# A change to a kernel

A Trainium2 kernel in Tile. Each change is traced through the code before it is run; then its result is given, and at the end why.

## The inputs

From the reference program:

~~~python
D_MODEL = 1024
BATCH = 1
SEQ = 512
DEPTH = 2
HEAD_DIM = 64
N_HEADS_MOBA = 4
N_HEADS_FOX = 4
N_HEADS_MLA = 4
N_HEADS_DIL = 4
W_MOBA = N_HEADS_MOBA * HEAD_DIM
W_FOX = N_HEADS_FOX * HEAD_DIM
W_DIL = N_HEADS_DIL * HEAD_DIM
MOBA_BLOCK = 256
MOBA_TOPK = 3
MOBA_Q_CHUNK = 64
Q_BLOCK = 128
MLA_Q_RANK = 192
MLA_KV_RANK = 128
MLA_NOPE_DIM = 64
MLA_ROPE_DIM = 32
MLA_V_DIM = 64
MLA_Q_UP = N_HEADS_MLA * (MLA_NOPE_DIM + MLA_ROPE_DIM)
MLA_KV_UP = N_HEADS_MLA * (MLA_NOPE_DIM + MLA_V_DIM)
W_MLA = N_HEADS_MLA * MLA_V_DIM
DILATED_CONFIGS = ((128, 1), (512, 4), (2048, 16))
ROPE_THETA = 10000.0
RMS_EPS = 1e-6
D_FF = -(-8 * D_MODEL // (3 * 256)) * 256
IN_SIZES = (3 * W_MOBA, 3 * W_FOX, N_HEADS_FOX, MLA_Q_RANK, MLA_KV_RANK, MLA_ROPE_DIM, 3 * W_DIL)
D_IN = 3 * W_MOBA + 3 * W_FOX + N_HEADS_FOX + MLA_Q_RANK + MLA_KV_RANK + MLA_ROPE_DIM + 3 * W_DIL
MIX_WIDTH = W_MOBA + W_FOX + W_MLA + W_DIL
kernel_name = "hybrid_parallel_heads_decoder"
def setup_inputs(seed: int = 0) -> dict:
    key = jax.random.key(seed)
    ks = jax.random.split(key, 16)
    f32 = jnp.float32
    def nrm(k, shape, fan_in):
        return jax.random.normal(k, shape, f32) * (fan_in ** -0.5)
    def gain(k, dim):
        return 1.0 + 0.02 * jax.random.normal(k, (DEPTH, dim), f32)
    x = jax.random.normal(ks[0], (BATCH, SEQ, D_MODEL), f32)
    positions = jnp.broadcast_to(jnp.arange(SEQ, dtype=jnp.int32)[None, :], (BATCH, SEQ))
    return {
        "x": x,
        "positions": positions,
        "w_in": nrm(ks[1], (DEPTH, D_MODEL, D_IN), D_MODEL),
        "b_forget": 0.1 * jax.random.normal(ks[2], (DEPTH, N_HEADS_FOX), f32),
        "g_mla_q": gain(ks[3], MLA_Q_RANK),
        "w_mla_q_up": nrm(ks[4], (DEPTH, MLA_Q_RANK, MLA_Q_UP), MLA_Q_RANK),
        "g_mla_kv": gain(ks[5], MLA_KV_RANK),
        "w_mla_kv_up": nrm(ks[6], (DEPTH, MLA_KV_RANK, MLA_KV_UP), MLA_KV_RANK),
        "w_out": nrm(ks[7], (DEPTH, MIX_WIDTH, D_MODEL), MIX_WIDTH),
        "g_pre_mix": gain(ks[8], D_MODEL),
        "g_post_mix": gain(ks[9], D_MODEL),
        "w_gate": nrm(ks[10], (DEPTH, D_MODEL, D_FF), D_MODEL),
        "w_up": nrm(ks[11], (DEPTH, D_MODEL, D_FF), D_MODEL),
        "w_down": nrm(ks[12], (DEPTH, D_FF, D_MODEL), D_FF),
        "g_pre_ffn": gain(ks[13], D_MODEL),
        "g_post_ffn": gain(ks[14], D_MODEL),
    }
def setup_inputs(seed=0):
    import zlib
    import numpy as np
    out = dict(_drawn_inputs(seed))
    spreads = {}
    factors = {'g_mla_q': 8.0, 'g_mla_kv': 7.451, 'g_post_ffn': 3.47, 'b_forget': 6.057}
    for name, (base, spread) in spreads.items():
        noise = np.random.default_rng([zlib.crc32(name.encode()), seed]).standard_normal(out[name].shape)
        drawn = base * np.exp(spread * noise) if base else spread * noise
        out[name] = __import__('jax').numpy.asarray(drawn.astype(out[name].dtype))
    for name, factor in factors.items():
        out[name] = (out[name] * factor).astype(out[name].dtype)
    return out
~~~

## The kernel

This version passes the check below. Parts that the changes do not touch are left out, as marked.

~~~python
import math
import numpy as np
import concourse.bass as bass
import concourse.tile as tile
from concourse import mybir
from concourse._compat import with_exitstack
F32 = mybir.dt.float32
F32R = mybir.dt.float32r
I32 = mybir.dt.int32
AF = mybir.ActivationFunctionType
ALU = mybir.AluOpType
PSUM = bass.MemoryType.PSUM
P = 128
S = 512
NT = S // P
D = 1024
KD = D // P
FF = 2816
KF = FF // P
EPS = 1e-6
NEG = -1e30
C_MOBA, C_FOX, C_LAT, C_DIL = 0, 768, 1536, 1892
N_LAT = 356
NR, NTMP, NPART, WRAW, WSPL = 12, 4, 2, 5, 6
NKL = 2
PRW = P * NT * (NT + 1) // 2
SHARE_MIX, SHARE_HEADS, SHARE_FFN = 4, 10, 2
L_CQ, L_CKV, L_KR = 4, 196, 324
K_ID, K_TRI, K_CAUSAL, K_DIL, K_SGN, K_FQ, K_FR = 0, 128, 256, 768, 1280, 1281, 1282
K_SEL = K_FR + 16
K_ROW = K_SEL + 4
K_ALL = K_ROW + 4
def _constants():
# ... lines 34 to 36 left out
    c[:, K_TRI:K_TRI + P] = p[:, None] <= p[None, :]
    d = p[:, None] - np.arange(S)[None, :] + (S - P)
    c[:, K_CAUSAL:K_CAUSAL + S] = np.where(d >= 0, 0.0, NEG)
    m = (d <= 128).astype(int) + (d % 4 == 0) + (d % 16 == 0)
    c[:, K_DIL:K_DIL + S] = np.where((d >= 0) & (m > 0), np.log(np.maximum(m, 1)), NEG)
    c[:, K_SGN] = np.where(p % 64 < 32, -1.0, 1.0)
    c[:, K_FQ] = (10000.0 ** (-(p % 32) / 32.0)).astype(np.float32)
    c[:, K_FR:K_FR + 16] = (10000.0 ** (-np.arange(16) / 16.0)).astype(np.float32)
    r = np.arange(16)
    for o in (0, 32):
        c[o + r, K_SEL + r % 4] = 1.0
        c[o + r, K_ROW + r // 4] = -1.0
    return c
def _two_pi_parts():
    parts, rest = [], 2.0 * math.pi
    for _ in range(3):
        e = math.floor(math.log2(rest)) - 7
        v = math.floor(rest / 2.0 ** e) * 2.0 ** e
        parts.append(v)
        rest -= v
    parts.append(float(np.float32(rest)))
    return parts
def f32(ap):
    return ap.bitcast(F32)
@with_exitstack
def decoder(ctx, tc, x, positions, w_in, b_forget, g_mla_q, w_mla_q_up, g_mla_kv, w_mla_kv_up,
            w_out, g_pre_mix, g_post_mix, w_gate, w_up, w_down, g_pre_ffn, g_post_ffn, consts, out):
    nc = tc.nc
    depth = w_in.shape[0]
    keep = ctx.enter_context(tc.tile_pool(name="keep", bufs=1))
    wp = ctx.enter_context(tc.tile_pool(name="wp", bufs=1))
    small = ctx.enter_context(tc.tile_pool(name="small", bufs=8))
    ps_mm = ctx.enter_context(tc.tile_pool(name="ps_mm", bufs=3, space=PSUM))
    ps_s = ctx.enter_context(tc.tile_pool(name="ps_s", bufs=2, space=PSUM))
    ps_t = ctx.enter_context(tc.tile_pool(name="ps_t", bufs=2, space=PSUM))
    ps_o = ctx.enter_context(tc.tile_pool(name="ps_o", bufs=1, space=PSUM))
    def bank(pool, name):
        return pool.tile([P, 512], F32, name=name, tag=pool.name)
    scratch = ctx.enter_context(tc.tile_pool(name="scratch", bufs=1, space=bass.MemoryType.DRAM))
    x_mid = [scratch.tile([S, D], F32, name=f"x_mid{l}") for l in range(depth - 1)]
    def R(dt, name):
        return keep.tile([P, 512], dt, name=name, tag="ring", bufs=NR)
    def T(dt, name):
        return keep.tile([P, 512], dt, name=name, tag="temp", bufs=NTMP)
    def H(name):
        return keep.tile([P, 512], F32, name=name, tag="part", bufs=NPART)
    def slot(tag, dt, name):
        n = 6 if tag == "E" else 4
        return keep.tile([P, n, 512], dt, name=name, tag="slot" + tag)[:, 0:4, :]
    def load_x(l, t):
        xt = [R(F32, "xt") for _ in range(2)]
        src = x[0] if l == 0 else x_mid[l - 1]
        for c in range(2):
            nc.sync.dma_start(xt[c], src[t * P:(t + 1) * P, 512 * c:512 * c + 512])
        return xt
    cst = keep.tile([P, K_ALL], F32, name="cst")
    x0 = load_x(0, 0)
    nc.scalar.dma_start(cst[:, K_ID:K_TRI], consts[:, K_ID:K_TRI])
    ident = cst[:, K_ID:K_ID + P]
    tri = cst[:, K_TRI:K_TRI + P]
    ones = keep.tile([P, P], F32, name="ones")
    nc.vector.memset(ones, 1.0)
    warm = small.tile([P, 1], F32, name="warm", tag="warm", bufs=1)
    nc.scalar.activation(warm, ones[:, 0:1], AF.Square)
    mhalf = keep.tile([P, 2], F32, name="mhalf")
    nc.vector.memset(mhalf, -0.5)
    cosT = keep.tile([P, S], F32, name="cosT")
    sinT = keep.tile([P, S], F32, name="sinT")
    cosN = keep.tile([P, NT, 16], F32, name="cosN")
    sinN = keep.tile([P, NT, 16], F32, name="sinN")
    ptb = [keep.tile([P, 512], F32R, name=f"ptb{i}") for i in range(2)]
    for z in ptb:
        nc.vector.memset(f32(z[:, 0:P]), 0.0)
    klz = [[keep.tile([P, 512], F32R, name=f"klz{i}{j}") for j in range(NKL)] for i in range(2)]
    klz_turn = [0]
    for i in range(2):
        for z in klz[i]:
            nc.gpsimd.memset(f32(z[64 - 64 * i:128 - 64 * i]), 0.0)
    cpad = keep.tile([P, P], F32, name="cpad")
    nc.gpsimd.memset(cpad, 0.0)
    sel = keep.tile([P, 4], F32R, name="sel")
    def gain(src, l, queue=nc.scalar):
        g = [R(F32, "gain") for _ in range(2)]
        for c in range(2):
            queue.dma_start(g[c], src[l:l + 1, 512 * c:512 * c + 512].broadcast_to([P, 512]))
        return g
    chunk_no = [0]
    pool_share = [SHARE_MIX]
    def weights(src, shape, into=None):
        raw = wp.tile([P] + shape, F32, name="wraw", tag="wraw", bufs=WRAW)
        if into is None:
            hi = wp.tile([P] + shape, F32R, name="whi", tag="whi", bufs=WSPL)
            lo = wp.tile([P] + shape, F32R, name="wlo", tag="wlo", bufs=WSPL)
        else:
            hi, lo = into
        nc.sync.dma_start(raw, src)
        nc.scalar.copy(hi, raw)
        chunk_no[0] += 1
        if pool_share[0] and chunk_no[0] % pool_share[0] == 0:
            nc.gpsimd.tensor_tensor(lo, raw, f32(hi), op=ALU.subtract)
        else:
            nc.vector.tensor_tensor(lo, raw, f32(hi), op=ALU.subtract)
        return hi, lo
    def weights_twice(src, shape):
        raw = wp.tile([P] + shape, F32, name="wraw", tag="wraw", bufs=WRAW)
        hi = wp.tile([P] + shape, F32R, name="whi", tag="whi", bufs=WSPL)
        lo = wp.tile([P] + shape, F32R, name="wlo", tag="wlo", bufs=WSPL)
        for i in range(2):
            nc.sync.dma_start(raw[64 * i:64 * i + 64], src)
        nc.scalar.copy(hi, raw)
        nc.vector.tensor_tensor(lo[0:64], raw[0:64], f32(hi[0:64]), op=ALU.subtract)
        nc.gpsimd.memset(f32(lo[64:128]), 0.0)
        return hi, lo
    def w_cols(l, c0, n, k0, kn):
        return w_in[l, k0 * P:(k0 + kn) * P, c0:c0 + n].rearrange("(k p) c -> p k c", p=P)
    def weights_v(l, c0, i):
        return weights(w_cols(l, c0, 256, 2 * i, 2), [2, 256])
    last_mm = [None]
    def mm3(ps, a_hi, a_lo, b_hi, b_lo, start, stop):
        nc.tensor.matmul(ps, a_hi, b_hi, start=start, stop=False)
        nc.tensor.matmul(ps, a_hi, b_lo, start=False, stop=False)
        last_mm[0] = nc.tensor.matmul(ps, a_lo, b_hi, start=False, stop=stop)
    def pre_norm(t, xt, g, h):
        hn, r = norm_stats(xt)
        norm_scale(xt, g, hn, r)
        return norm_turn(t, norm_transpose(hn), h)
    def norm_stats(xt):
        ss = small.tile([P, 2], F32, name="ss", tag="ss")
        hn = [T(F32, "hn") for _ in range(2)]
        for j in range(2):
            square_mean(hn[j], xt[j], ss[:, j:j + 1])
        return hn, row_rstd(ss)
    def norm_scale(xt, g, hn, r):
        for j in range(2):
            nc.vector.scalar_tensor_tensor(hn[j], xt[j], r, g[j], op0=ALU.mult, op1=ALU.mult)
        return hn
    def norm_transpose(hn):
        pts = []
        for j in range(2):
            pt = bank(ps_t, "hnT")
            for k in range(4):
                nc.tensor.transpose(pt[:, k * P:(k + 1) * P], hn[j][:, k * P:(k + 1) * P], ident)
            pts.append(pt)
        return pts
    def norm_turn(t, pts, h):
        for j in range(2):
            v = pts[j].rearrange("p (k t) -> p k t", k=4)
            hi, lo = [h[i][j][:, :, t * P:(t + 1) * P] for i in range(2)]
            last = nc.scalar.copy(hi, v), nc.vector.tensor_tensor(lo, v, f32(hi), op=ALU.subtract)
        return last
    def square_mean(junk, src, ss):
        nc.scalar.activation(junk, src, AF.Square, scale=D ** -0.5, accum_out=ss)
    def row_rstd(ss):
        r = small.tile([P, 1], F32, name="rstd", tag="rstd")
        nc.gpsimd.tensor_scalar(r, ss[:, 0:1], ss[:, 1:2], EPS, op0=ALU.add, op1=ALU.add)
        nc.gpsimd.tensor_tensor(r, r, mhalf[:, 0:1], op=ALU.pow)
        return r
    def rope_tables():
        pos = T(F32, "pos")
        posn = small.tile([P, NT], F32, name="posn", tag="posn", bufs=1)
        posi = T(I32, "posi")
        posni = small.tile([P, NT], I32, name="posni", tag="posni", bufs=1)
        nc.scalar.dma_start(posi, positions[0:1, :].broadcast_to([P, S]))
        nc.scalar.dma_start(posni, positions.rearrange("o (t p) -> p (o t)", p=P))
        nc.vector.tensor_copy(pos, posi)
        nc.vector.tensor_copy(posn, posni)
        nc.vector.tensor_scalar(pos, pos, cst[:, K_FQ:K_FQ + 1], None, op0=ALU.mult)
        angn = small.tile([P, NT * 16], F32, name="angn", tag="angn", bufs=1)
        for t in range(NT):
            nc.vector.tensor_scalar(angn[:, 16 * t:16 * (t + 1)], cst[:, K_FR:K_FR + 16], posn[:, t:t + 1], None, op0=ALU.mult)
        kn = small.tile([P, NT * 16], F32, name="kn", tag="kn", bufs=1)
        magic = 1.5 * 2.0 ** 23
        pi = 3.1415925
        for ang, k, ct, st in ((angn, kn, cosN.rearrange("p t j -> p (t j)"), sinN.rearrange("p t j -> p (t j)")),
                               (pos, f32(posi), cosT, sinT)):
            nc.vector.tensor_scalar(k, ang, 1.0 / (2.0 * math.pi), magic, op0=ALU.mult, op1=ALU.add)
            nc.vector.tensor_scalar(k, k, magic, None, op0=ALU.subtract)
            for c in _two_pi_parts():
                nc.vector.scalar_tensor_tensor(ang, k, -c, ang, op0=ALU.mult, op1=ALU.add)
            nc.vector.tensor_scalar(ang, ang, pi, -pi, op0=ALU.min, op1=ALU.max)
            nc.vector.tensor_scalar(k, ang, -1.0, None, op0=ALU.mult)
            nc.vector.tensor_tensor(k, k, ang, op=ALU.max)
            nc.vector.tensor_scalar(k, k, -1.0, math.pi / 2.0, op0=ALU.mult, op1=ALU.add)
            nc.scalar.activation(ct, k, AF.Sin)
            nc.scalar.activation(st, ang, AF.Sin)
        nc.vector.tensor_scalar(sinT, sinT, cst[:, K_SGN:K_SGN + 1], None, op0=ALU.mult)
    def mixing(l, h_in, in_slots, out_slots, w_first):
        def hh(k, ts=slice(0, S)):
            return h_in[0][k // 4][:, k % 4, ts]
        def hl(k, ts=slice(0, S)):
            return h_in[1][k // 4][:, k % 4, ts]
        mix = {}
        def proj_v(c0, tag):
            w = []
            vt = new_v(tag)
            def fetch():
                w.extend(w_first if w_first and c0 == C_FOX + 512 else [weights_v(l, c0, i) for i in range(4)])
            def step(t):
                ps = bank(ps_mm, "ps_v")
                ts = slice(t * P, (t + 1) * P)
                for k in range(KD):
                    hi, lo = w[k // 2]
                    mm3(ps[:, 0:256], hh(k, ts), hl(k, ts), hi[:, k % 2, :], lo[:, k % 2, :], k == 0, k == KD - 1)
                    yield 0.33
                put_v(vt, t, ps[:, 0:256].rearrange("p (a b d) -> p a b d", a=2, b=2))
            return vt, [(None if t else fetch, lambda t=t: step(t), 2.6) for t in range(NT)]
        def new_v(tag):
            return slot(tag, F32R, "v").rearrange("p t (c d) -> p t c d", d=64)
        def put_v(vt, t, src):
            v = vt[:, t].rearrange("p (a c) d -> p a c d", a=2)
            hi, lo = v[:, :, 0:4:3, :], v[:, :, 1:3, :]
            nc.scalar.copy(hi, src)
            nc.vector.tensor_tensor(lo, src, f32(hi), op=ALU.subtract)
        def fetch_T(c0):
            return [weights(w_cols(l, c0, P, 4 * i, 4), [4, P]) for i in range(2)]
        def proj_T(w):
            ps = bank(ps_mm, "ps_qk")
            for i in range(2):
                hi, lo = w[i]
                for j in range(4):
                    k = 4 * i + j
                    mm3(ps, hi[:, j, :], lo[:, j, :], hh(k), hl(k), k == 0, k == KD - 1)
                    yield 0.65
            return ps
        def rope(ps, scale):
            a = T(F32, "rope_a")
            b = T(F32, "rope_b")
            nc.scalar.mul(a, ps, scale)
            for i in range(4):
                o = i ^ 1
                nc.scalar.dma_start(b[32 * o:32 * o + 32, :], a[32 * i:32 * i + 32, :])
            nc.vector.tensor_tensor(a, a, cosT, op=ALU.mult)
            nc.gpsimd.tensor_tensor(b, b, sinT, op=ALU.mult)
            nc.vector.tensor_tensor(a, a, b, op=ALU.add)
            return a
        def q_pair(src, scale):
            r = []
            for i in range(2):
                q = R(F32R, "q_stk")
                own, oth = slice(64 * i, 64 * i + 64), slice(64 - 64 * i, 128 - 64 * i)
                nc.scalar.mul(q[own], src[own], scale)
                nc.vector.scalar_tensor_tensor(q[oth], src[own], scale, f32(q[own]), op0=ALU.mult, op1=ALU.subtract)
                r.append(q)
            return r
        def k_pair(src):
            r = []
            turn = klz_turn[0] % NKL
            klz_turn[0] += 1
            for i in range(2):
                kh = R(F32R, "kh_stk")
                kl = klz[i][turn]
                own, oth = slice(64 * i, 64 * i + 64), slice(64 - 64 * i, 128 - 64 * i)
                nc.scalar.copy(kh[own], src[own])
                nc.scalar.copy(kh[oth], src[own])
                nc.vector.tensor_tensor(kl[own], src[own], f32(kh[own]), op=ALU.subtract)
                r.append((kh, kl))
            return r
        def proj_qk(c0, rotary):
            passes = {}
            q = {}
            w = {}
            def fetch(j):
                w[j] = fetch_T(c0 + P * (2 * (j % 2) + j // 2))
            def step_q(i):
                ps = yield from proj_T(w[2 * i])
                q[i] = q_pair(rope(ps, 0.125), 1.0) if rotary else q_pair(ps, 0.125)
            def step_k(i):
                ps = yield from proj_T(w[2 * i + 1])
                for j, (kh, kl) in enumerate(k_pair(rope(ps, 1.0) if rotary else ps)):
                    passes[2 * i + j] = [(q[i][j], kh), (q[i][j], kl)]
            return passes, [(lambda j=j: fetch(j), lambda j=j: (step_k if j % 2 else step_q)(j // 2), 5.2) for j in range(4)]
        units_done = [0]
        half_mix = {}
        fox_add = {}
        def attention(e0, tag, passes, vt, bias, spans, outer, more=None):
            units = [(h, sp) for sp in spans for h in range(4)] if outer else [(h, sp) for h in range(4) for sp in spans]
            return [(attend(e0, tag, h, sp[0], sp[1], passes, vt, bias, more), sum(sp) * (sp[1] - sp[0]) + sp[1], lambda h=h: h in passes)
                    for h, sp in units]
        def run(steps):
            for fetch, go, _ in steps:
                if fetch:
                    fetch()
                for _ in go():
                    pass
        def weave(parts):
            steps = [st for _, fill in parts for st in fill]
            def stream():
                for fetch, go, _ in steps:
                    if fetch:
                        fetch()
                    yield from go()
            work = stream()
            owed = [0.0]
            def spend(cost):
                owed[0] += cost
                while owed[0] > 0:
                    got = next(work, None)
                    if got is None:
                        owed[0] = 0.0
                        return
                    owed[0] -= got
            plan = []
            for units, fill in parts:
                rate = sum(f[2] for f in fill) / sum(u[1] for u in units)
                plan += [(gen, rate * weight, ready) for gen, weight, ready in units]
            def begin(i):
                while not plan[i][2]():
                    owed[0] -= next(work)
                next(plan[i][0])
            begin(0)
            for i, (gen, cost, _) in enumerate(plan):
                if i + 1 < len(plan):
                    begin(i + 1)
                for _ in gen:
                    spend(cost / 2)
            spend(1e9)
        def attend(e0, tag, h, qa, qb, passes, vt, bias, more):
            neg = small.tile([P, NT], F32, name="neg", tag="neg", bufs=3)
            e = e0 + h // 2
            nq = qb - qa
            den = small.tile([P, nq], F32, name="den", tag="den", bufs=4)
            pr = keep.tile([P, PRW], F32, name="pr", tag="pr", bufs=2)
            offs = {}
            off = 0
            for qt in range(qa, qb):
                nk = (qt + 1) * P
                ps = bank(ps_s, "ps_s")
                w = max(256, nk)
                terms = passes[h] + ([more[h]] if more else [])
                n = len(terms)
                for i, (a, b) in enumerate(terms):
                    nc.tensor.matmul(ps[:, 0:w], a if a.shape[-1] == P else a[:, qt * P:(qt + 1) * P], b[:, 0:w],
                                     start=i == 0, stop=i == n - 1)
                p = pr[:, off:off + nk]
                nc.vector.tensor_tensor_reduce(p, ps[:, 0:nk], bias(h, qt, p), scale=-1.0, scalar=3e38,
                                               op0=ALU.add, op1=ALU.min, accum_out=neg[:, qt:qt + 1])
                nc.scalar.activation(p, p, AF.Exp, bias=neg[:, qt:qt + 1], scale=-1.0, accum_out=den[:, qt - qa:qt - qa + 1])
                offs[qt] = off
                off += nk
                if qt >= qb - 2:
                    new = range(qa, qt + 1) if qt == qb - 2 else [qt]
                    d = den[:, new[0] - qa:qt - qa + 1]
                    nc.vector.reciprocal(d, d)
                    for t in new:
                        p = pr[:, offs[t]:offs[t] + (t + 1) * P]
                        nc.gpsimd.tensor_scalar(p, p, den[:, t - qa:t - qa + 1], 1.0, op0=ALU.mult, op1=ALU.mult)
            yield
            ncol = (qb - qa) * P
            po = bank(ps_o, "ps_o")
            ops = {}
            def turn(blocks, hi, lo):
                pt = bank(ps_t, "pT")
                for i, (kt, qt) in enumerate(blocks):
                    nc.tensor.transpose(pt[:, i * P:(i + 1) * P], pr[:, offs[qt] + kt * P:offs[qt] + (kt + 1) * P], ident)
                n = len(blocks) * P
                nc.scalar.copy(hi, pt[:, 0:n])
                nc.vector.tensor_tensor(lo, pt[:, 0:n], f32(hi), op=ALU.subtract)
            def weigh(kt):
                mh, ml, o = ops[kt]
                v = vt[:, kt, 2 * h:2 * h + 2, :].rearrange("p a d -> p (a d)")
                nc.tensor.matmul(o, v, mh, start=kt == 0, stop=False)
                nc.tensor.matmul(o, v, ml, start=False, stop=kt == qb - 1)
            def turn_last():
                hi, lo = ptb
                turn([(qb - 1, qb - 1), (qb - 2, qb - 2), (qb - 2, qb - 1)], hi[:, P:512], lo[:, P:512])
                o = po[:, ncol - 256:ncol]
                ops[qb - 1] = (hi[:, 0:256], lo[:, 0:256], o)
                ops[qb - 2] = (hi[:, 256:512], lo[:, 256:512], o)
            units_done[0] += 1
# ... lines 406 to 420 left out
            if nq == 4:
                turn_last()
            if qb > 2:
                weigh(0)
                weigh(1)
                yield
            for kt in range(qb - 2, qb):
                weigh(kt)
            cols = slice(qa * P, qb * P)
            own, oth = slice(64 * (h % 2), 64 * (h % 2) + 64), slice(64 - 64 * (h % 2), 128 - 64 * (h % 2))
            if h % 2 == 0:
                half_mix[e, qa] = (H("mixf"), H("mixt"))
            mf, mt = half_mix[e, qa]
            nc.scalar.copy(mt[own, 0:ncol], po[oth, 0:ncol])
            nc.vector.tensor_tensor(mf[own, 0:ncol], po[own, 0:ncol], mt[own, 0:ncol], op=ALU.add)
            if h % 2 == 1:
                if e0 not in mix:
                    m = slot(tag, F32R, "mix")
                    for i in range(2):
                        mix[e0 + i] = (m[:, 2 * i, :], m[:, 2 * i + 1, :])
                mh, ml = mix[e]
                nc.scalar.copy(mh[:, cols], mf[:, 0:ncol])
                nc.gpsimd.tensor_tensor(ml[:, cols], mf[:, 0:ncol], f32(mh[:, cols]), op=ALU.subtract)
        def window(col):
            return lambda h, qt, tmp: cst[:, col + (NT - 1 - qt) * P:col + S]
        vt_fox, steps = proj_v(C_FOX + 512, out_slots[0])
        latq = slot(out_slots[3], F32, "lat")
        lat = [latq[:, t, :] for t in range(NT)]
        steps[0][0]()
        lat_hi = keep.tile([P, KD, N_LAT], F32R, name="lat_hi", tag="slotE")
        lat_lo = [slot(s, F32R, "lat_lo") for s in out_slots[1:3]]
        wl = [weights(w_in[l, k * P:(k + 1) * P, C_LAT:C_LAT + N_LAT], [N_LAT],
                      into=(lat_hi[:, k, :], lat_lo[k // 4][:, k % 4, 0:N_LAT])) for k in range(KD)]
        for t in range(NT):
            for _ in steps[t][1]():
                pass
            ps = bank(ps_mm, "ps_lat")
            ts = slice(t * P, (t + 1) * P)
            for k in range(KD):
                mm3(ps[:, 0:N_LAT], hh(k, ts), hl(k, ts), *wl[k], k == 0, k == KD - 1)
            nc.scalar.copy(lat[t][:, 0:N_LAT], ps[:, 0:N_LAT])
        fox_passes, fox_qk = proj_qk(C_FOX, False)
        run(fox_qk[:1])
        if l == 0:
            with tc.issue_after(normed[0].ins):
                nc.scalar.dma_start(cst[:, K_TRI:], consts[:, K_TRI:])
            nc.vector.tensor_copy(sel, cst[:, K_SEL:K_SEL + 4])
        bf = small.tile([P, 4], F32, name="bf", tag="bf", bufs=1)
        nc.sync.dma_start(bf, b_forget[l:l + 1, :].broadcast_to([P, 4]))
        fg = small.tile([P, NT, 4], F32, name="fg", tag="fg", bufs=1)
        ab = small.tile([P, NT, 4], F32, name="ab", tag="fab", bufs=1)
        ex = small.tile([P, NT, 4], F32, name="ex", tag="fex", bufs=1)
        up = small.tile([P, NT, 4], F32, name="up", tag="fup", bufs=1)
        for t in range(NT):
            nc.vector.tensor_tensor(fg[:, t, :], lat[t][:, 0:4], bf, op=ALU.add)
        nc.vector.tensor_scalar(ab, fg, -1.0, None, op0=ALU.mult)
        nc.vector.tensor_tensor(ab, ab, fg, op=ALU.min)
        nc.scalar.activation(ex, ab, AF.Exp)
        nc.vector.tensor_scalar(up, ex, 1.0, None, op0=ALU.add)
        nc.vector.tensor_scalar(ab, up, -1.0, None, op0=ALU.add)
        nc.vector.tensor_tensor(ex, ex, ab, op=ALU.subtract)
        nc.scalar.activation(ab, up, AF.Ln)
        nc.vector.reciprocal(up, up)
        nc.vector.tensor_tensor(ex, ex, up, op=ALU.mult)
        nc.vector.tensor_tensor(ab, ab, ex, op=ALU.add)
        nc.vector.tensor_scalar(fg, fg, 0.0, None, op0=ALU.min)
        nc.vector.tensor_tensor(fg, fg, ab, op=ALU.subtract)
        if l == 0:
            with tc.issue_after(normed[0].ins), tc.issue_after(normed[1].ins):
                rope_tables()
        gains_lat = R(F32, "gqkv")
        gq, gkv = gains_lat[:, 0:192], gains_lat[:, 192:320]
        nc.sync.dma_start(gq, g_mla_q[l:l + 1, :].broadcast_to([P, 192]))
        nc.sync.dma_start(gkv, g_mla_kv[l:l + 1, :].broadcast_to([P, P]))
        jk = T(F32, "jk")
        pq0, pq1 = bank(ps_t, "cq0T"), bank(ps_t, "cq1T")
        pkv = bank(ps_s, "ckvT")
        for t in range(NT):
            ss = small.tile([P, 2], F32, name="ss2", tag="ss2")
            zq, zkv = lat[t][:, L_CQ:L_CKV], lat[t][:, L_CKV:L_KR]
            nc.scalar.activation(jk[:, 0:192], zq, AF.Square, accum_out=ss[:, 0:1])
            nc.scalar.activation(jk[:, 192:320], zkv, AF.Square, accum_out=ss[:, 1:2])
            r = small.tile([P, 2], F32, name="r2", tag="r2")
            nc.gpsimd.tensor_scalar(r[:, 0:1], ss[:, 0:1], 1.0 / 192, EPS, op0=ALU.mult, op1=ALU.add)
            nc.gpsimd.tensor_scalar(r[:, 1:2], ss[:, 1:2], 1.0 / 128, EPS, op0=ALU.mult, op1=ALU.add)
            nc.gpsimd.tensor_tensor(r, r, mhalf, op=ALU.pow)
            nc.vector.scalar_tensor_tensor(zq, zq, r[:, 0:1], gq, op0=ALU.mult, op1=ALU.mult)
            nc.vector.scalar_tensor_tensor(zkv, zkv, r[:, 1:2], gkv, op0=ALU.mult, op1=ALU.mult)
            ts = slice(t * P, (t + 1) * P)
            nc.tensor.transpose(pq0[:, ts], lat[t][:, L_CQ:L_CQ + P], ident)
            nc.tensor.transpose(pq1[0:64, ts], lat[t][:, L_CQ + P:L_CKV], ident)
            nc.tensor.transpose(pkv[:, ts], zkv, ident)
        def split(src, rows=P):
            hi, lo = R(F32R, "sp_hi"), R(F32R, "sp_lo")
            nc.scalar.copy(hi[0:rows], src)
            nc.vector.tensor_tensor(lo[0:rows], src, f32(hi[0:rows]), op=ALU.subtract)
            return hi[0:rows], lo[0:rows]
# ... lines 518 to 520 left out
        nc.vector.tensor_tensor(q1[64:128], pq1[0:64], f32(q1[0:64]), op=ALU.subtract)
        run(fox_qk[1:2])
        wq0 = weights(w_mla_q_up[l, 0:P, :], [384])
        wq1 = weights_twice(w_mla_q_up[l, P:192, :], [384])
        wkv = weights(w_mla_kv_up[l], [512])
        nat = keep.tile([P, 8, 4, 96], F32, name="nat", tag="slotE")
# ... lines 527 to 529 left out
        def rope_nat(x1, x2, c, s, o1, o2, t1):
            nc.vector.tensor_tensor(o1, x1, c, op=ALU.mult)
            nc.vector.tensor_tensor(t1, x2, s, op=ALU.mult)
            nc.vector.tensor_tensor(o1, o1, t1, op=ALU.subtract)
            nc.vector.tensor_tensor(o2, x2, c, op=ALU.mult)
            nc.vector.tensor_tensor(t1, x1, s, op=ALU.mult)
            nc.vector.tensor_tensor(o2, o2, t1, op=ALU.add)
        rk = small.tile([P, NT, 32], F32, name="rk", tag="rk", bufs=1)
        t4 = small.tile([P, NT, 16], F32, name="t4", tag="t4", bufs=1)
        kr = latq[:, :, L_KR:N_LAT]
        rope_nat(kr[:, :, 0:16], kr[:, :, 16:32], cosN, sinN, rk[:, :, 0:16], rk[:, :, 16:32], t4)
        for t in range(NT):
            ts = slice(t * P, (t + 1) * P)
            ps = bank(ps_mm, "ps_qup")
            mm3(ps[:, 0:384], q0[0][:, ts], q0[1][:, ts], wq0[0], wq0[1], True, False)
            nc.tensor.matmul(ps[:, 0:384], q1[:, ts], wq1[0], start=False, stop=False)
            nc.tensor.matmul(ps[:, 0:384], q1[:, ts], wq1[1], start=False, stop=True)
            qr = small.tile([P, 4, 32], F32, name="qr", tag="qr", bufs=2)
            t1 = small.tile([P, 4, 16], F32, name="t1", tag="t1", bufs=2)
            pv = ps[:, 0:384].rearrange("p (h d) -> p h d", h=4)
            nc.scalar.mul(qn[t][:, :, 0:64], pv[:, :, 0:64], 96.0 ** -0.5)
            nc.scalar.mul(qr, pv[:, :, 64:96], 96.0 ** -0.5)
            rope_nat(qr[:, :, 0:16], qr[:, :, 16:32], cosN[:, t, None, :].to_broadcast([P, 4, 16]),
                     sinN[:, t, None, :].to_broadcast([P, 4, 16]), qn[t][:, :, 64:80], qn[t][:, :, 80:96], t1)
            ps = bank(ps_mm, "ps_kvup")
            mm3(ps, kvT[0][:, ts], kvT[1][:, ts], wkv[0], wkv[1], True, True)
            kv = ps.rearrange("p (h c d) -> p h c d", h=4, c=2)
            nc.scalar.copy(kn[t][:, :, 0:64], kv[:, :, 0, :])
            put_v(vt_mla, t, ps.rearrange("p (a b c d) -> p a b c d", a=2, b=2, c=2)[:, :, :, 1, :])
            nc.vector.tensor_copy(kn[t][:, :, 64:96], rk[:, t, None, :].to_broadcast([P, 4, 32]))
        pta = slot(out_slots[3], F32R, "pta")
        mla_passes = {}
        def mla_head(h):
            qk = []
            for src in (qn, kn):
                pt = bank(ps_t, "natT")
                for t in range(NT):
                    nc.tensor.transpose(pt[0:96, t * P:(t + 1) * P], src[t][:, h, :], ident)
                qk.append(split(pt[0:96], 96))
            (qh, ql), (kh, kl) = qk
            mla_passes[h] = [(qh, kh), (ql, kh), (qh, kl)]
            yield 0.9
        heads = [(None, lambda h=h: mla_head(h), 0.9) for h in range(4)]
        vt_moba, v_moba = proj_v(C_MOBA + 512, out_slots[2])
        moba_passes, moba_qk = proj_qk(C_MOBA, True)
        dil_passes, dil_qk = proj_qk(C_DIL, True)
        psc = bank(ps_s, "ps_cum")
        fgs = fg.rearrange("p t h -> p (t h)")
        for u in range(NT):
            nc.tensor.matmul(psc[:, 4 * u:16], ones if u else tri, fgs[:, 0:16 - 4 * u], start=u == 0, stop=u == NT - 1)
        chi = small.tile([P, 16], F32R, name="chi", tag="chi", bufs=1)
        nc.vector.tensor_copy(chi, psc[:, 0:16])
        nc.vector.tensor_copy(cpad[:, 0:16], f32(chi))
        nc.vector.tensor_tensor(cpad[:, 32:48], psc[:, 0:16], f32(chi), op=ALU.subtract)
        pct = bank(ps_t, "cumT")
        nc.tensor.transpose(pct[:, 0:P], cpad, ident)
        crow = T(F32R, "crow")
        nc.vector.tensor_tensor(crow.rearrange("p (t q) -> p t q", q=P), pct[:, None, 0:P].to_broadcast([P, NT, P]),
                                cst[:, K_ROW:K_ROW + 4, None].to_broadcast([P, NT, P]), op=ALU.mult)
        for h in range(4):
            fox_add[h] = (sel[:, h:h + 1].to_broadcast([P, P]), crow)
        run(heads[:1])
        vt_dil, v_dil = proj_v(C_DIL + 512, "E")
        causal = window(K_CAUSAL)
        early, late = [2, 3, 4, 5, 0, 1], [6, 7]
        wo = {}
        xt = []
        gains = []
        h2 = []
        park = {}
        def fetch_early(c):
            room = [None] * len(early)
            if c == 0:
                q = [slot(out_slots[i], F32R, "wearly") for i in (0, 1)]
                room = [(a[:, 2 * i, :], a[:, 2 * i + 1, :]) for a in q for i in range(2)] + [None] * 2
            for e, into in zip(early, room):
                wo[e, c] = weights(w_out[l, e * P:(e + 1) * P, 512 * c:512 * c + 512], [512], into=into)
        def fetch_late(c):
            q = slot(in_slots[1 + 2 * c], F32R, "wlate")
            for i, e in enumerate(late):
                wo[e, c] = weights(w_out[l, e * P:(e + 1) * P, 512 * c:512 * c + 512], [512],
                                   into=(q[:, 2 * i, :], q[:, 2 * i + 1, :]))
        def project(t, c, es):
            ts = slice(t * P, (t + 1) * P)
            ps = bank(ps_mm, "ps_out")
            for i, e in enumerate(es):
                mm3(ps, mix[e][0][:, ts], mix[e][1][:, ts], *wo[e, c], i == 0, i == len(es) - 1)
                yield 0.65
            return ps
        def parked(t, c):
            if c == 0:
                if not park:
                    park["q"] = slot(in_slots[2], F32, "park")
                park[t, c] = park["q"][:, t, :]
            else:
                park[t, c] = keep.tile([P, PRW], F32, name="park", tag="pr", bufs=2)[:, 0:512]
            return park[t, c]
        def step_first(t, c, es):
            ps = yield from project(t, c, es)
            nc.scalar.copy(parked(t, c), ps)
        def close(t, ys):
            ss = small.tile([P, 2], F32, name="ssp", tag="ssp")
            for c in range(2):
                jk = T(F32, "jk2")
                square_mean(jk, ys[c], ss[:, c:c + 1])
                nc.vector.tensor_tensor(park[t, c], ys[c], gains[0][c], op=ALU.mult)
            r = row_rstd(ss)
            for c in range(2):
                nc.vector.scalar_tensor_tensor(xt[t][c], park[t, c], r, xt[t][c], op0=ALU.mult, op1=ALU.add)
            hn, r = norm_stats(xt[t])
            norm_scale(xt[t], gains[1], hn, r)
            def turn(behind):
                with tc.issue_after(behind.ins):
                    norm_turn(t, norm_transpose(hn), h2)
            turns.append(turn)
        turns = []
        def prepare():
            gains.extend([gain(g_post_mix, l), gain(g_pre_ffn, l)])
            xt.extend(load_x(l, t) for t in range(NT))
            h2.extend(new_h(out_slots))
            fetch_early(1)
        def step_last(t):
            ps = yield from project(t, 1, early + late)
            parked(t, 1)
            close(t, [park[t, 0], ps])
        def step_close(t):
            for c in range(2):
                ps = yield from project(t, c, late)
                nc.vector.tensor_tensor(park[t, c], ps, park[t, c], op=ALU.add)
            close(t, [park[t, 0], park[t, 1]])
        def fetch_first():
            fetch_late(0)
            fetch_late(1)
        fox = attention(2, "M0", fox_passes, vt_fox, causal, [(0, NT)], False, fox_add)
        mla = attention(4, "M1", mla_passes, vt_mla, causal, [(0, NT)], False)
        moba = attention(0, "M2", moba_passes, vt_moba, causal, [(0, NT)], False)
        dil = attention(6, in_slots[0], dil_passes, vt_dil, window(K_DIL), [(0, 2), (2, 4)], True)
        pool_share[0] = SHARE_HEADS
        weave([(fox, fox_qk[2:] + v_moba + heads[1:]),
               (mla, moba_qk[:2] + v_dil),
               (moba, moba_qk[2:] + dil_qk[:1] + [(lambda: fetch_early(0), lambda: iter(()), 0)] + dil_qk[1:]),
               (dil[0:4], [(fetch_first, lambda: step_first(2, 0, early), 3.9), (None, lambda: step_first(3, 0, early), 3.9)]),
               (dil[4:8], [(None, lambda: step_first(0, 0, early + late), 5.2), (None, lambda: step_first(1, 0, early + late), 5.2),
                           (prepare, lambda: step_last(0), 5.2), (None, lambda: step_last(1), 5.2),
                           (None, lambda: step_first(2, 1, early), 5.1)])])
        run([(None, lambda: step_first(3, 1, early), 0)])
        turns[0](last_mm[0])
        run([(None, lambda: step_close(2), 0)])
        turns[1](last_mm[0])
        run([(None, lambda: step_close(3), 0)])
        return xt, h2, turns[2:]
    def ffn(l, xt, h, turns, f_slots, after):
        fq = []
        for tag in f_slots + ["M0", "M1"]:
            q = slot(tag, F32, "f")
            fq += [q[:, i, :] for i in range(4)]
        def w_of(src, j, into=(None, None)):
            cs = slice(j * P, (j + 1) * P)
            return [weights(src[l, 4 * i * P:4 * (i + 1) * P, cs].rearrange("(k p) c -> p k c", p=P), [4, P], into=into[i])
                    for i in range(2)]
        def block(ps, w, hs):
            for k in range(KD):
                hi, lo = w[k // 4]
                mm3(ps[:, hs], hi[:, k % 4, :], lo[:, k % 4, :], h[0][k // 4][:, k % 4, hs], h[1][k // 4][:, k % 4, hs],
                    k == 0, k == KD - 1)
        pool_share[0] = SHARE_FFN
        room = keep.tile([P, 6, 512], F32R, name="w_half", tag="slotE")
# ... lines 697 to 708 left out
        e = keep.tile([P, 6, 512], F32R, name="sum3", tag="slotE")
        prs = [keep.tile([P, PRW], F32R, name="sum2", tag="pr", bufs=2) for _ in range(2)]
# ... lines 711 to 719 left out
            def back(a, b, q):
                q = two(q)
                hi, lo = [f32(h[i][a][:, 2 * c:2 * c + 2, half[b]]) for i in range(2)]
                nc.gpsimd.tensor_tensor(q, hi, lo, op=ALU.add)
                return q
            def put(n, v):
                hi, lo = place[n][0][c], place[n][1][c]
                nc.scalar.copy(hi, v)
                nc.vector.tensor_tensor(lo, v, f32(hi), op=ALU.subtract)
# ... lines 729 to 740 left out
        def raw_of(src, j, i):
            raw = wp.tile([P, 4, P], F32, name="wraw", tag="wraw", bufs=WRAW)
            nc.sync.dma_start(raw, src[l, 4 * i * P:4 * (i + 1) * P, j * P:(j + 1) * P].rearrange("(k p) c -> p k c", p=P))
            return raw
        def split_w(raw):
            hi = wp.tile([P, 4, P], F32R, name="whi", tag="whi", bufs=WSPL)
            lo = wp.tile([P, 4, P], F32R, name="wlo", tag="wlo", bufs=WSPL)
            nc.scalar.copy(hi, raw)
            nc.vector.tensor_tensor(lo, raw, f32(hi), op=ALU.subtract)
            return hi, lo
        def combine(a, b, op):
            s = T(F32, "wsum").rearrange("p (k c) -> p k c", c=P)
            nc.vector.tensor_tensor(s, a, b, op=op)
            return s
        def product(pool, w, n):
            ps = bank(pool, "ps_7")[:, 0:256]
            for k in range(4):
                mm3(ps, w[0][:, k, :], w[1][:, k, :], ops[n][0][k], ops[n][1][k], k == 0, k == 3)
            return ps
        def two_blocks(src, j, d1, d2):
            def add(to, a, b):
                nc.vector.tensor_tensor(to, a, b, op=ALU.add)
            c11, c12, c21, c22 = [d[:, s] for d in (d1, d2) for s in half]
# ... lines 764 to 809 left out
        def load(j, into=None, w_into=(None, None)):
            fh, fl = into or (T(F32R, "fh"), T(F32R, "fl"))
            nc.scalar.copy(fh, fq[j])
            nc.vector.tensor_tensor(fl, fq[j], f32(fh), op=ALU.subtract)
            return fh, fl, [weights(w_down[l, j * P:(j + 1) * P, 512 * c:512 * c + 512], [512], into=w_into[c]) for c in range(2)]
        def step(t, j, fh, fl, w, cs=(0, 1)):
            ts = slice(t * P, (t + 1) * P)
            for c in cs:
                mm3(acc[t][c], fh[:, ts], fl[:, ts], w[c][0], w[c][1], j == 0, j == KF - 1)
# ... lines 819 to 825 left out
        for t in range(NT):
# ... lines 827 to 830 left out
            ss = small.tile([P, 2], F32, name="ssp", tag="ssp")
# ... lines 832 to 839 left out
    def new_h(slots):
        tiles = [slot(s, F32R, "h") for s in slots]
        return (tiles[0:2], tiles[2:4])
# ... lines 843 to 877 left out
        def after(t):
            dst = out[0] if l + 1 == depth else x_mid[l]
            for c in range(2):
                nc.sync.dma_start(dst[t * P:(t + 1) * P, 512 * c:512 * c + 512], xt[t][c])
            if l + 1 < depth:
                if not nxt:
                    nxt.append(gain(g_pre_mix, l + 1))
                    nxt.append(new_h(set_b))
                pre_norm(t, xt[t], nxt[0], nxt[1])
# ... lines 887 to 890 left out
_INS = ["x", "positions", "w_in", "b_forget", "g_mla_q", "w_mla_q_up", "g_mla_kv", "w_mla_kv_up", "w_out",
        "g_pre_mix", "g_post_mix", "w_gate", "w_up", "w_down", "g_pre_ffn", "g_post_ffn"]
def kernel(**inputs):
# ... lines 894 to 898 left out
    for name, a in named:
        arrays[f"in_{name}_dram"] = a
        args.append(nc.dram_tensor(f"in_{name}_dram", a.shape, mybir.dt.from_np(a.dtype), kind="ExternalInput").ap())
    o = nc.dram_tensor("out_0_dram", (1, S, D), F32, kind="ExternalOutput").ap()
# ... lines 903 to 907 left out
~~~

## The check

Each version is built for the chip and then run in the instruction-level simulator with its race detector on. The run must end, and the outputs must be finite and agree with the reference within bounds. A version can fail by a data race, a semaphore race, a deadlock, NaN or inf, wrong values, a read of memory that it has not written, or a refusal by the build. The simulator fills memory that was never written with NaN and refuses most reads of bytes that still belong to an earlier tile. Tile gives a tile its slot at its first write; tiles of one tag take their slots in the order in which the code first writes them, while other ready work may be reordered; a deadlock over slots is found when the kernel is built.

## Change 1, to the kernel above

~~~diff
--- before.py
+++ after.py
@@ -43,7 +43,7 @@
     c[:, K_FQ] = (10000.0 ** (-(p % 32) / 32.0)).astype(np.float32)
     c[:, K_FR:K_FR + 16] = (10000.0 ** (-np.arange(16) / 16.0)).astype(np.float32)
     r = np.arange(16)
-    for o in (0, 32):
+    for o in (0, 32, 64, 96):
         c[o + r, K_SEL + r % 4] = 1.0
         c[o + r, K_ROW + r // 4] = -1.0
     return c
@@ -114,7 +114,6 @@
             nc.gpsimd.memset(f32(z[64 - 64 * i:128 - 64 * i]), 0.0)
     cpad = keep.tile([P, P], F32, name="cpad")
     nc.gpsimd.memset(cpad, 0.0)
-    sel = keep.tile([P, 4], F32R, name="sel")
     def gain(src, l, queue=nc.scalar):
         g = [R(F32, "gain") for _ in range(2)]
         for c in range(2):
@@ -278,7 +277,7 @@
                 nc.vector.scalar_tensor_tensor(q[oth], src[own], scale, f32(q[own]), op0=ALU.mult, op1=ALU.subtract)
                 r.append(q)
             return r
-        def k_pair(src):
+        def k_pair(src, clear):
             r = []
             turn = klz_turn[0] % NKL
             klz_turn[0] += 1
@@ -286,6 +285,8 @@
                 kh = R(F32R, "kh_stk")
                 kl = klz[i][turn]
                 own, oth = slice(64 * i, 64 * i + 64), slice(64 - 64 * i, 128 - 64 * i)
+                if clear:
+                    nc.gpsimd.memset(f32(kl[oth]), 0.0)
                 nc.scalar.copy(kh[own], src[own])
                 nc.scalar.copy(kh[oth], src[own])
                 nc.vector.tensor_tensor(kl[own], src[own], f32(kh[own]), op=ALU.subtract)
@@ -300,17 +301,22 @@
             def step_q(i):
                 ps = yield from proj_T(w[2 * i])
                 q[i] = q_pair(rope(ps, 0.125), 1.0) if rotary else q_pair(ps, 0.125)
+                if not rotary:
+                    for j in range(2):
+                        own, oth = slice(64 * j, 64 * j + 64), slice(64 - 64 * j, 128 - 64 * j)
+                        z = fox_q[:, 2 * i + j, :]
+                        nc.gpsimd.tensor_copy(z[own], f32(q[i][j][own]))
+                        nc.gpsimd.tensor_copy(z[oth], cst[oth, K_SEL + 2 * i + j:K_SEL + 2 * i + j + 1].to_broadcast([64, S]))
             def step_k(i):
                 ps = yield from proj_T(w[2 * i + 1])
-                for j, (kh, kl) in enumerate(k_pair(rope(ps, 1.0) if rotary else ps)):
-                    passes[2 * i + j] = [(q[i][j], kh), (q[i][j], kl)]
+                for j, (kh, kl) in enumerate(k_pair(rope(ps, 1.0) if rotary else ps, c0 == C_MOBA)):
+                    passes[2 * i + j] = [(q[i][j], kh), (q[i][j] if rotary else fox_q[:, 2 * i + j, :], kl)]
             return passes, [(lambda j=j: fetch(j), lambda j=j: (step_k if j % 2 else step_q)(j // 2), 5.2) for j in range(4)]
         units_done = [0]
         half_mix = {}
-        fox_add = {}
-        def attention(e0, tag, passes, vt, bias, spans, outer, more=None):
+        def attention(e0, tag, passes, vt, bias, spans, outer):
             units = [(h, sp) for sp in spans for h in range(4)] if outer else [(h, sp) for h in range(4) for sp in spans]
-            return [(attend(e0, tag, h, sp[0], sp[1], passes, vt, bias, more), sum(sp) * (sp[1] - sp[0]) + sp[1], lambda h=h: h in passes)
+            return [(attend(e0, tag, h, sp[0], sp[1], passes, vt, bias), sum(sp) * (sp[1] - sp[0]) + sp[1], lambda h=h: h in passes)
                     for h, sp in units]
         def run(steps):
             for fetch, go, _ in steps:
@@ -350,7 +356,7 @@
                 for _ in gen:
                     spend(cost / 2)
             spend(1e9)
-        def attend(e0, tag, h, qa, qb, passes, vt, bias, more):
+        def attend(e0, tag, h, qa, qb, passes, vt, bias):
             neg = small.tile([P, NT], F32, name="neg", tag="neg", bufs=3)
             e = e0 + h // 2
             nq = qb - qa
@@ -362,10 +368,10 @@
                 nk = (qt + 1) * P
                 ps = bank(ps_s, "ps_s")
                 w = max(256, nk)
-                terms = passes[h] + ([more[h]] if more else [])
+                terms = passes[h]
                 n = len(terms)
                 for i, (a, b) in enumerate(terms):
-                    nc.tensor.matmul(ps[:, 0:w], a if a.shape[-1] == P else a[:, qt * P:(qt + 1) * P], b[:, 0:w],
+                    nc.tensor.matmul(ps[:, 0:w], a[:, qt * P:(qt + 1) * P], b[:, 0:w],
                                      start=i == 0, stop=i == n - 1)
                 p = pr[:, off:off + nk]
                 nc.vector.tensor_tensor_reduce(p, ps[:, 0:nk], bias(h, qt, p), scale=-1.0, scalar=3e38,
@@ -451,6 +457,11 @@
         lat_lo = [slot(s, F32R, "lat_lo") for s in out_slots[1:3]]
         wl = [weights(w_in[l, k * P:(k + 1) * P, C_LAT:C_LAT + N_LAT], [N_LAT],
                       into=(lat_hi[:, k, :], lat_lo[k // 4][:, k % 4, 0:N_LAT])) for k in range(KD)]
+        gains_lat = R(F32, "gqkv")
+        gq, gkv = gains_lat[:, 0:192], gains_lat[:, 192:320]
+        nc.sync.dma_start(gq, g_mla_q[l:l + 1, :].broadcast_to([P, 192]))
+        nc.sync.dma_start(gkv, g_mla_kv[l:l + 1, :].broadcast_to([P, P]))
+        jk = T(F32, "jk")
         for t in range(NT):
             for _ in steps[t][1]():
                 pass
@@ -459,12 +470,22 @@
             for k in range(KD):
                 mm3(ps[:, 0:N_LAT], hh(k, ts), hl(k, ts), *wl[k], k == 0, k == KD - 1)
             nc.scalar.copy(lat[t][:, 0:N_LAT], ps[:, 0:N_LAT])
+            ss = small.tile([P, 2], F32, name="ss2", tag="ss2")
+            zq, zkv = lat[t][:, L_CQ:L_CKV], lat[t][:, L_CKV:L_KR]
+            nc.scalar.activation(jk[:, 0:192], zq, AF.Square, accum_out=ss[:, 0:1])
+            nc.scalar.activation(jk[:, 192:320], zkv, AF.Square, accum_out=ss[:, 1:2])
+            r = small.tile([P, 2], F32, name="r2", tag="r2")
+            nc.gpsimd.tensor_scalar(r[:, 0:1], ss[:, 0:1], 1.0 / 192, EPS, op0=ALU.mult, op1=ALU.add)
+            nc.gpsimd.tensor_scalar(r[:, 1:2], ss[:, 1:2], 1.0 / 128, EPS, op0=ALU.mult, op1=ALU.add)
+            nc.gpsimd.tensor_tensor(r, r, mhalf, op=ALU.pow)
+            nc.vector.scalar_tensor_tensor(zq, zq, r[:, 0:1], gq, op0=ALU.mult, op1=ALU.mult)
+            nc.vector.scalar_tensor_tensor(zkv, zkv, r[:, 1:2], gkv, op0=ALU.mult, op1=ALU.mult)
         fox_passes, fox_qk = proj_qk(C_FOX, False)
+        fox_q = slot("M2", F32R, "fox_q")
         run(fox_qk[:1])
         if l == 0:
             with tc.issue_after(normed[0].ins):
                 nc.scalar.dma_start(cst[:, K_TRI:], consts[:, K_TRI:])
-            nc.vector.tensor_copy(sel, cst[:, K_SEL:K_SEL + 4])
         bf = small.tile([P, 4], F32, name="bf", tag="bf", bufs=1)
         nc.sync.dma_start(bf, b_forget[l:l + 1, :].broadcast_to([P, 4]))
         fg = small.tile([P, NT, 4], F32, name="fg", tag="fg", bufs=1)
@@ -488,24 +509,10 @@
         if l == 0:
             with tc.issue_after(normed[0].ins), tc.issue_after(normed[1].ins):
                 rope_tables()
-        gains_lat = R(F32, "gqkv")
-        gq, gkv = gains_lat[:, 0:192], gains_lat[:, 192:320]
-        nc.sync.dma_start(gq, g_mla_q[l:l + 1, :].broadcast_to([P, 192]))
-        nc.sync.dma_start(gkv, g_mla_kv[l:l + 1, :].broadcast_to([P, P]))
-        jk = T(F32, "jk")
         pq0, pq1 = bank(ps_t, "cq0T"), bank(ps_t, "cq1T")
         pkv = bank(ps_s, "ckvT")
         for t in range(NT):
-            ss = small.tile([P, 2], F32, name="ss2", tag="ss2")
-            zq, zkv = lat[t][:, L_CQ:L_CKV], lat[t][:, L_CKV:L_KR]
-            nc.scalar.activation(jk[:, 0:192], zq, AF.Square, accum_out=ss[:, 0:1])
-            nc.scalar.activation(jk[:, 192:320], zkv, AF.Square, accum_out=ss[:, 1:2])
-            r = small.tile([P, 2], F32, name="r2", tag="r2")
-            nc.gpsimd.tensor_scalar(r[:, 0:1], ss[:, 0:1], 1.0 / 192, EPS, op0=ALU.mult, op1=ALU.add)
-            nc.gpsimd.tensor_scalar(r[:, 1:2], ss[:, 1:2], 1.0 / 128, EPS, op0=ALU.mult, op1=ALU.add)
-            nc.gpsimd.tensor_tensor(r, r, mhalf, op=ALU.pow)
-            nc.vector.scalar_tensor_tensor(zq, zq, r[:, 0:1], gq, op0=ALU.mult, op1=ALU.mult)
-            nc.vector.scalar_tensor_tensor(zkv, zkv, r[:, 1:2], gkv, op0=ALU.mult, op1=ALU.mult)
+            zkv = lat[t][:, L_CKV:L_KR]
             ts = slice(t * P, (t + 1) * P)
             nc.tensor.transpose(pq0[:, ts], lat[t][:, L_CQ:L_CQ + P], ident)
             nc.tensor.transpose(pq1[0:64, ts], lat[t][:, L_CQ + P:L_CKV], ident)
@@ -581,13 +588,16 @@
         nc.vector.tensor_copy(chi, psc[:, 0:16])
         nc.vector.tensor_copy(cpad[:, 0:16], f32(chi))
         nc.vector.tensor_tensor(cpad[:, 32:48], psc[:, 0:16], f32(chi), op=ALU.subtract)
+        nc.vector.tensor_copy(cpad[:, 64:112], cpad[:, 0:48])
         pct = bank(ps_t, "cumT")
         nc.tensor.transpose(pct[:, 0:P], cpad, ident)
         crow = T(F32R, "crow")
         nc.vector.tensor_tensor(crow.rearrange("p (t q) -> p t q", q=P), pct[:, None, 0:P].to_broadcast([P, NT, P]),
                                 cst[:, K_ROW:K_ROW + 4, None].to_broadcast([P, NT, P]), op=ALU.mult)
-        for h in range(4):
-            fox_add[h] = (sel[:, h:h + 1].to_broadcast([P, P]), crow)
+        for i in range(2):
+            oth = slice(64 - 64 * i, 128 - 64 * i)
+            for z in klz[i]:
+                nc.gpsimd.tensor_copy(z[oth], f32(crow[oth]))
         run(heads[:1])
         vt_dil, v_dil = proj_v(C_DIL + 512, "E")
         causal = window(K_CAUSAL)
@@ -660,7 +670,7 @@
         def fetch_first():
             fetch_late(0)
             fetch_late(1)
-        fox = attention(2, "M0", fox_passes, vt_fox, causal, [(0, NT)], False, fox_add)
+        fox = attention(2, "M0", fox_passes, vt_fox, causal, [(0, NT)], False)
         mla = attention(4, "M1", mla_passes, vt_mla, causal, [(0, NT)], False)
         moba = attention(0, "M2", moba_passes, vt_moba, causal, [(0, NT)], False)
         dil = attention(6, in_slots[0], dil_passes, vt_dil, window(K_DIL), [(0, 2), (2, 4)], True)
~~~

### Trace

1. Hunks in order.
 - `_constants`: offsets become (0, 32, 64, 96), so columns K_SEL and K_ROW gain rows 64..79 and 96..111.
 - The `sel` tile is removed.
 - `k_pair(src, clear)`: a GpSimd memset of `kl[oth]` when `clear` is set.
 - `step_q`: for fox, GpSimd copies fill `fox_q[:, 2i+j, :]` from `q[i][j][own]` and from a broadcast column of `cst` at K_SEL.
 - `step_k`: `clear` is `c0 == C_MOBA`; the fox second pass uses `fox_q`.
 - `fox_add` and `more` are removed from `attention` and `attend`; the matmul slices `a` always.
 - `gains_lat`, its two DMAs and `jk` move up ahead of the projection loop, and the latent norm moves into it.
 - `fox_q = slot("M2", ...)` is added; the copy into `sel` is removed.
 - The later latent loop keeps only `zkv` and the transposes.
 - `cpad[:, 64:112]` is copied from `cpad[:, 0:48]`; `crow[oth]` goes into every `klz[i]`.

2. Constants. K_DIL + 512 = 1280 matches K_SGN; K_FR = 1282, K_SEL = 1298, K_ROW = 1302, K_ALL = 1306. For o = 96, r = 15 the row is 111, inside 128. Column h of K_SEL holds 1 where r % 4 == h, and K_ROW column t holds -1 where r // 4 == t. The new rows repeat the same pattern. Lines 34 to 36 of `_constants` are left out, but the four offsets are printed.

3. `sel` had two uses: the copy from `cst` and `fox_add`. Both go. The role of `sel` passes to `cst[oth, K_SEL+...]`, so the writer of those bytes must precede the new read. That is taken up in step 5.

4. `k_pair` and the `klz` turns. Per layer the sequence is fox step_k(0) turn 0, fox step_k(1) turn 1, moba turns 0 and 1, dil turns 0 and 1. Can dil meet stale crow rows? Moba clears both turns in both `klz[i]`: `nc.gpsimd.memset(f32(kl[oth]), 0.0)`. Dil then finds zeros. Can moba's memset cut off fox's readers? The fox matmuls are traced in the first weave part and moba's k steps in the second, so Tile sees a write after reads on the same tile and orders it. In the next layer crow is written again over both turns. This closes.

5. `step_q` for fox. The new read is `nc.gpsimd.tensor_copy(z[oth], cst[oth, K_SEL + 2 * i + j:K_SEL + 2 * i + j + 1].to_broadcast([64, S]))`. Who writes columns 1298..1301 of `cst` first? At the start only `nc.scalar.dma_start(cst[:, K_ID:K_TRI], consts[:, K_ID:K_TRI])` runs, columns 0..127. The rest comes from `nc.scalar.dma_start(cst[:, K_TRI:], consts[:, K_TRI:])`, inside `if l == 0`, printed after `run(fox_qk[:1])`.

6. What does `run(fox_qk[:1])` trace? In `proj_qk(C_FOX, False)` entry j = 0 has `fetch(0)` and `(step_k if j % 2 else step_q)(j // 2)`, thus step_q(0). `run` exhausts the generator, so the code after `proj_T` executes: q[0] is made by `q_pair(ps, 0.125)`, `not rotary` is true, and for j = 0 the copy reads `cst[64:128, 1298:1299]`, for j = 1 it reads `cst[0:64, 1299:1300]`. In layer 0 both are traced before the DMA that writes these columns.

7. Could scheduling rescue it? Tile takes dependencies from the order of accesses. The read comes first, so the later DMA becomes a write after a read and must wait for the GpSimd copy. `tc.issue_after(normed[0].ins)` only adds an edge on the DMA's side, for the Scalar queue; it does not move the DMA before the copy. In the old code `sel` was copied after the DMA line, which respected the order; the removed copy held that position. Could another printed line fill the columns? `cst` is named once as a tile and has two DMA writes only; `rope_tables` reads it. The file's later left-out lines cannot precede the read unless they stand before `mixing` at l = 0 (lines 843 to 877 call it, left out), and the printed DMA for `K_TRI:` being inside `mixing` is the load of those columns. The bytes are unwritten at the read on every schedule.

8. What follows from it? `cst` has its slot from its first DMA, so the access is in bounds and in the right tile, but columns 1298 and 1299 have never been written. The simulator fills them with NaN. The copy puts NaN into rows 64..127 of `fox_q[:, 0, :]` and rows 0..63 of `fox_q[:, 1, :]`, and the fox score matmul would carry it into every score of heads 0 and 1. Step_q(1) is traced in the first weave part, after the DMA, so heads 2 and 3 read proper data. Layer 1 also reads proper data.

9. `fox_q` slot. Tag slotM2 has one buffer of 4 x 512 x 4 = 8192 bytes per partition, shared with moba's `mix`, tag "M2". The last readers of `fox_q` are the fox score matmuls; the first write of moba's `mix` comes after head 1 of moba, two weave parts later. The slot frees in time. The GpSimd operands are all in SBUF, so the Trainium skill's ban on GpSimd touching PSUM is respected.

10. The moved norm. `gains_lat` takes a ring slot before the fox q tiles, and its last reader is the new loop's last trip, t = 3. `jk` is one of four temps and is released after that loop. `ss` and `r` are written before they are read in each trip, and `latq` columns 4..323 are written by `nc.scalar.copy(lat[t][:, 0:N_LAT], ...)` just before. `fg` reads columns 0..3 and `kr` columns 324..355, untouched by the scaling. This closes.

11. The decay rows. `cpad[:, 64:112]` takes columns 0..47, so after the transpose partitions 64..79 hold chi and 96..111 the residue; partitions 16..31 and 80..95 are zero. Then `klz[0]` rows 64..127 and `klz[1]` rows 0..63 take `crow`. With the selector rows in `fox_q` the second pass adds the same decay as `fox_add` did, and `passes[2i+j]` pairs `fox_q[:, 2i+j, :]` with `klz[j]`, so the halves agree. Given written constants, the arithmetic would hold.

12. Weighing. The only fault found is the read of `cst` columns 1298 and 1299 in layer 0, before their only DMA, certain on every schedule. NaN in the scores is its consequence and comes later. The slots, the clears and the moved norm close. The forecast is a failure by a read of memory never written, with NaN as the second name for the same event.

Verdict before the run: it reads memory that it has not written, or goes out of bounds (chance of passing: 3 in 100).

### Result

The version read memory that it had not written, or went out of bounds.

~~~text
RuntimeError: Attempt to read data for sbuf tensor cst_79 (id: 6) accessed memory that's uninitialized
~~~

## Trying a fix

Steps 5 to 7 found this fault: the tensor `cst_79` of the message is `cst`, whose columns 1298 and 1299 `step_q(0)` reads before their DMA. The repair must trace that DMA before `run(fox_qk[:1])`; one move serves both reads.

~~~diff
--- before.py
+++ after.py
@@ -483,8 +483,8 @@
         fox_passes, fox_qk = proj_qk(C_FOX, False)
         fox_q = slot("M2", F32R, "fox_q")
-        run(fox_qk[:1])
         if l == 0:
             with tc.issue_after(normed[0].ins):
                 nc.scalar.dma_start(cst[:, K_TRI:], consts[:, K_TRI:])
+        run(fox_qk[:1])
         bf = small.tile([P, 4], F32, name="bf", tag="bf", bufs=1)
         nc.sync.dma_start(bf, b_forget[l:l + 1, :].broadcast_to([P, 4]))
~~~

Both GpSimd copies then read after the write of their columns and wait for its completion. The moved DMA keeps its queue and its edge behind `normed[0]`, which exists before `mixing`, and takes no new slot, so a circular wait is unlikely. The remaining risk is a fault hidden until now, in the `slotM2` reuse, the GpSimd copies into partition halves or the crow rows; steps 4, 9 and 11 give no sign of one. Chance of passing: 89 in 100.

The patched version passed the check.

The run confirms that the moved load cures the read in the simulator's check; the patched version was not run on a chip. The DMA keeps its queue and `issue_after`, and no part of the change is given up. The forecast's claim that `normed[0]` exists before `mixing` rests on left-out lines, though the mixing code already used it.

## Why change 1 failed

The rule comes from the code and the message: under Tile, a read takes its data from writes traced before it. Before the change, the selector columns were first read by `nc.vector.tensor_copy(sel, cst[:, K_SEL:K_SEL + 4])`, placed after their load. On a chip (not run) the copies would take whatever SBUF held as selectors of fox heads 0 and 1 in layer 0, so the results could be wrong.

The trace in hindsight. The forecast was right. Steps 5 to 7 decided it.

Step 4 says "moba's k steps in the second": only the first is there, in `moba_qk[:2]`; the other lies in `moba_qk[2:]`, in the third part. Its conclusion is unaffected, since both parts come after fox's units.

The NaN in step 8 was not reached; the message shows the read itself refused. Steps 2 and 7 touch left-out lines. The pass of the patched version supports the slot, `klz` and decay-row closings in the simulator only.

To carry over. When a change replaces a staged copy of a constant by direct reads of the constant tile, find the load of exactly those columns and check that it is traced before the first such read, including reads inside generators that an early `run` exhausts.
